# A change to a kernel

A Trainium2 kernel in Tile. Each change is traced through the code before it is run; then its result is given, and at the end why.

## The inputs

From the reference program:

~~~python
D_MODEL = 1024
BATCH = 1
SEQ = 256
DEPTH = 2
D_MIX = D_MODEL
GLA_HEADS = 4
GLA_DK = 64
GLA_DV = 128
GLA_QK = GLA_HEADS * GLA_DK
GLA_WIDTH = GLA_HEADS * GLA_DV
GLA_LOWRANK = 16
GLA_TAU = 16.0
GLA_CHUNK = 64
SSD_HEADS = 8
SSD_HEADDIM = 64
SSD_WIDTH = SSD_HEADS * SSD_HEADDIM
SSD_GROUPS = 2
SSD_STATE = 64
SSD_BC = SSD_GROUPS * SSD_STATE
SSD_CONV = 4
SSD_CONV_DIM = SSD_WIDTH + 2 * SSD_BC
SSD_CHUNK = 128
D_FF = 3584
N_EXPERTS = 8
TOP_K = 2
EPS = 1e-6
IN_SIZES = (GLA_QK, GLA_QK, GLA_WIDTH, GLA_WIDTH, GLA_LOWRANK,
            SSD_WIDTH, SSD_WIDTH, SSD_BC, SSD_BC, SSD_HEADS)
IN_SPLITS = [int(s) for s in np.cumsum(IN_SIZES)[:-1]]
D_IN_PROJ = int(sum(IN_SIZES))
kernel_name = "hybrid_gla_ssd_adaln_moe_trunk"
~~~

The reference program's inputs, by name, type and shape:

~~~text
x: float32 [1, 256, 1024]
c: float32 [1, 1024]
ada_w: float32 [2, 1024, 6144]
ada_b: float32 [2, 6144]
norm1_w: float32 [2, 1024]
w_in: float32 [2, 1024, 2840]
gla_a_w: float32 [2, 16, 256]
gla_a_b: float32 [2, 256]
gla_norm_w: float32 [2, 128]
conv_w: float32 [2, 4, 768]
conv_b: float32 [2, 768]
dt_bias: float32 [2, 8]
a_log: float32 [2, 8]
d_skip: float32 [2, 8]
ssd_norm_w: float32 [2, 512]
w_out: float32 [2, 1024, 1024]
norm2_w: float32 [2, 1024]
ffn_w_gate: float32 [1, 1024, 3584]
ffn_w_up: float32 [1, 1024, 3584]
ffn_w_down: float32 [1, 3584, 1024]
router_w: float32 [1, 1024, 8]
moe_w_gate: float32 [1, 8, 1024, 3584]
moe_w_up: float32 [1, 8, 1024, 3584]
moe_w_down: float32 [1, 8, 3584, 1024]
final_norm_w: float32 [1024]
~~~

## The kernel

This version passes the check below.

~~~python
from contextlib import ExitStack
import concourse.bass as bass
import concourse.tile as tile
from concourse import mybir
from concourse._compat import with_exitstack
F = mybir.dt.float32
R = mybir.dt.float32r
I32 = mybir.dt.int32
U32 = mybir.dt.uint32
AF = mybir.ActivationFunctionType
OP = mybir.AluOpType
AX = mybir.AxisListType
P = 128
D = 1024
DK = D // P
NL = 2
FF = 3584
FC = 512
NFC = FF // FC
NE = 8
EPS = 1e-6
HP = 1500
def dram(ap, offset, dims):
    return bass.AP(tensor=ap.tensor, offset=ap.offset + offset, ap=dims)
@with_exitstack
def trunk(ctx: ExitStack, tc: tile.TileContext, a: dict, out: bass.AP):
    nc = tc.nc
    pe, dve, act, pool, sp = nc.tensor, nc.vector, nc.scalar, nc.gpsimd, nc.sync
    const = ctx.enter_context(tc.tile_pool(name="const", bufs=1))
    wpool = ctx.enter_context(tc.tile_pool(name="wpool", bufs=3))
    main = ctx.enter_context(tc.tile_pool(name="main", bufs=1))
    psum = ctx.enter_context(tc.tile_pool(name="psum", bufs=1, space=bass.MemoryType.PSUM))
    uid = [0]
    def nm(s):
        uid[0] += 1
        return f"{s}_{uid[0]}"
    def ps_mm():
        return psum.tile([P, 512], F, name=nm("mm"), tag="mm", bufs=3)
    def ps_t():
        return psum.tile([P, 512], F, name=nm("pt"), tag="t", bufs=1)
    def ps_y():
        return psum.tile([P, 2, 512], F, name=nm("y"), tag="y", bufs=2)
    c_rows = const.tile([DK, P], F, name="c_rows")
    sp.dma_start(c_rows, a["c"].rearrange("b (k p) -> (b k) p", p=P))
    x = main.tile([P, 2, D], F, name="x")
    jp = const.tile([P, P], I32, name="jp")
    pool.iota(jp, pattern=[[1, P]], base=0, channel_multiplier=-1)
    iota_s = const.tile([P, P], F, name="iota_s")
    pool.iota(iota_s, pattern=[[1, P]], base=0, channel_multiplier=0, allow_small_or_imprecise_dtypes=True)
    ident = const.tile([P, P], F, name="ident")
    dve.tensor_scalar(ident, jp, 0.0, None, op0=OP.is_equal)
    tri = const.tile([P, P], F, name="tri")
    dve.tensor_scalar(tri, jp, 0.0, None, op0=OP.is_ge)
    stri = const.tile([P, P], F, name="stri")
    dve.tensor_scalar(stri, jp, 0.0, None, op0=OP.is_gt)
    ones = const.tile([P, P], F, name="ones")
    pool.memset(ones, 1.0)
    btri = const.tile([P, P], F, name="btri")
    dve.tensor_scalar(btri, jp, 0.0, 1.0 / 16.0, op0=OP.is_ge, op1=OP.mult)
    dve.memset(btri[0:64, 64:128], 0.0)
    bmask = const.tile([P, P], I32, name="bmask")
    dve.tensor_scalar(bmask, jp, 0.0, None, op0=OP.is_ge)
    dve.memset(bmask[0:64, 64:128], 0)
    mhalf = const.tile([P, 8], F, name="mhalf")
    pool.memset(mhalf, -0.5)
    prow = const.tile([102, P], F, name="prow")
    brow = const.tile([96, P], F, name="brow")
    act.dma_start(brow, a["ada_b"].rearrange("l (s p) -> (l s) p", p=P))
    r0 = 0
    for name, n in (("norm1_w", 16), ("norm2_w", 16), ("gla_norm_w", 2), ("ssd_norm_w", 8), ("conv_b", 12)):
        act.dma_start(prow[r0:r0 + n, :], a[name].rearrange("l (k p) -> (l k) p", p=P))
        r0 += n
    act.dma_start(prow[r0:r0 + 48, :], a["conv_w"].rearrange("l w (k p) -> (l w k) p", p=P))
    dtb = const.tile([P, 3, NL, 8], F, name="dtb")
    for i, name in enumerate(("dt_bias", "a_log", "d_skip")):
        act.dma_start(dtb[:, i], dram(a[name], 0, [[0, P], [8, NL], [1, 8]]))
    gaw = const.tile([17, NL, 256], F, name="gaw")
    act.dma_start(gaw[0:16], a["gla_a_w"].rearrange("l r d -> r l d"))
    act.dma_start(gaw[16:17], a["gla_a_b"].rearrange("l (o d) -> o l d", o=1))
    rw = const.tile([P, DK, NE], F, name="rw")
    act.dma_start(rw, a["router_w"][0].rearrange("(k p) e -> p k e", p=P))
    pt = ps_t()
    pe.transpose(pt[:, :DK], c_rows, ident[:DK, :DK])
    s_col = const.tile([P, DK], F, name="s_col")
    act.activation(s_col, pt[:, :DK], AF.Silu)
    pt = ps_t()
    pe.transpose(pt[:, :102], prow, ident[:102, :102])
    pcol = const.tile([P, 102], F, name="pcol")
    dve.tensor_copy(pcol, pt[:, :102])
    pt = ps_t()
    pe.transpose(pt[:, :96], brow, ident[:96, :96])
    bcol = const.tile([P, 2, 6, DK], F, name="bcol")
    dve.tensor_copy(bcol.rearrange("p l j k -> p (l j k)"), pt[:, :96])
    def pc(base, l, per, k):
        i = base + l * per + k
        return pcol[:, i:i + 1]
    negA = const.tile([P, NL, 8], F, name="negA")
    act.activation(negA, dtb[:, 1], AF.Exp)
    dve.tensor_scalar_mul(negA, negA, -1.0)
    mods = const.tile([P, NL, 6, DK], F, name="mods")
    wide = {}
    def hp():
        return tc.high_priority(offset=HP)
    def raw_tile(view, shape):
        r = wpool.tile([P] + shape, F, name=nm("raw"), tag="raw", bufs=6)
        sp.dma_start(r, view)
        return r
    def halves(view, shape):
        r = raw_tile(view, shape)
        n = shape[0] // 2
        for i in range(2):
            src = r[:, i * n:(i + 1) * n]
            h = wpool.tile([P, n] + shape[1:], R, name=nm("wh"), tag="wh", bufs=4)
            act.activation(h, src, AF.Copy)
            lo = wpool.tile([P, n] + shape[1:], R, name=nm("wl"), tag="wl", bufs=4)
            dve.tensor_tensor(lo, src, h.bitcast(F), op=OP.subtract)
            yield i * n, n, h, lo
    def mm3(ps, xh, xl, wh, wl, start, stop):
        pe.matmul(ps, xh, wh, start=start, stop=False)
        pe.matmul(ps, xl, wh, start=False, stop=False)
        pe.matmul(ps, xh, wl, start=False, stop=stop)
    def ada_tile(l, j, i):
        w = a["ada_w"]
        r = raw_tile(w[l, i * 256:(i + 1) * 256, j * D:(j + 1) * D].rearrange("(k p) n -> p k n", p=P), [2, D])
        if i == 0:
            wide[l, j] = main.tile([P, D], F, name=nm("acc"), tag="adaacc", bufs=1)
        acc = wide[l, j]
        for kk in range(2):
            k = 2 * i + kk
            if k == 0:
                dve.tensor_scalar(acc, r[:, kk], s_col[:, k:k + 1], None, op0=OP.mult)
            else:
                dve.scalar_tensor_tensor(acc, r[:, kk], s_col[:, k:k + 1], acc, op0=OP.mult, op1=OP.add)
        if i == 3:
            p = ps_t()
            for k in range(DK):
                pe.matmul(p[:, k:k + 1], acc[:, k * P:(k + 1) * P], ones[:, 0:1], start=True, stop=True)
            dve.tensor_tensor(mods[:, l, j], p[:, :DK], bcol[:, l, j], op=OP.add)
    ada_order = [(l, j, i) for l in range(NL) for j in range(6) for i in range(4)]
    def ada(n):
        for _ in range(n):
            if ada_order:
                ada_tile(*ada_order.pop(0))
    def row_bcast(col, row=None):
        if row is None:
            row = main.tile([P, D], F, name=nm("row"), tag="row", bufs=1)
        for hf in range(2):
            p = ps_mm()
            for k in range(4):
                kk = hf * 4 + k
                pe.matmul(p[:, k * P:(k + 1) * P], col[:, kk:kk + 1].to_broadcast([P, P]), ident,
                          start=True, stop=True)
            act.activation(row[:, hf * 512:(hf + 1) * 512], p, AF.Copy)
        return row
    def rms_scale(src, t):
        xn = main.tile([P, D], F, name=nm("xn"), tag="xn", bufs=2)
        ss = main.tile([P, 1], F, name=nm("ss"), tag="ss", bufs=2)
        act.activation(xn, src, AF.Square, accum_out=ss)
        r = main.tile([P, 1], F, name=nm("rs"), tag="rs", bufs=2)
        dve.tensor_scalar(r, ss, 1.0 / D, EPS, op0=OP.mult, op1=OP.add)
        pool.tensor_tensor(r, r, mhalf[:, 0:1], op=OP.pow)
        return xn, r
    def split_cols(dst_h, dst_l, src, k, scale, bias):
        tmp = main.tile([P, 256], F, name=nm("sct"), tag="sct", bufs=2)
        if bias is None:
            act.activation(dst_h[:, k], src, AF.Copy, scale=scale)
            dve.tensor_scalar(tmp, src, scale, None, op0=OP.mult)
        else:
            act.activation(dst_h[:, k], src, AF.Identity, scale=scale, bias=bias)
            dve.tensor_scalar(tmp, src, scale, bias, op0=OP.mult, op1=OP.add)
        dve.tensor_tensor(dst_l[:, k], tmp, dst_h[:, k].bitcast(F), op=OP.subtract)
    def new_hT():
        h = main.tile([P, DK, 256], R, name=nm("hTh"), tag="hTh")
        lo = main.tile([P, DK, 256], R, name=nm("hTl"), tag="hTl")
        return h, lo
    def norm_T(l, base, jsc, jsh):
        am = main.tile([P, DK], F, name=nm("am"), tag="am", bufs=2)
        dve.scalar_tensor_tensor(am, mods[:, l, jsc], 1.0, pcol[:, base + l * 8:base + l * 8 + 8],
                                 op0=OP.add, op1=OP.mult)
        xs = []
        for t in range(2):
            xn, r = rms_scale(x[:, t], t)
            dve.tensor_scalar(xn, x[:, t], r, None, op0=OP.mult)
            xs.append(xn)
        hh, hl = new_hT()
        for k0 in range(0, DK, 2):
            p = ps_mm()
            for k in range(2):
                for t in range(2):
                    pe.transpose(p[:, k * 256 + t * P:k * 256 + (t + 1) * P],
                                 xs[t][:, (k0 + k) * P:(k0 + k + 1) * P], ident)
            for k in range(2):
                split_cols(hh, hl, p[:, k * 256:(k + 1) * 256], k0 + k, am[:, k0 + k:k0 + k + 1],
                           mods[:, l, jsh, k0 + k:k0 + k + 1])
        return hh, hl
    def mixer(l, mp):
        zpad_att, s_pad = [], []
        for t in range(2):
            z_t = mp.tile([P, 4, P], F, name=nm("attm"), tag=f"attm{t}")
            pool.memset(z_t, 0.0)
            zpad_att.append(z_t)
        for c in range(3):
            z_t = mp.tile([P, 4, P], F, name=nm("spad"), tag=f"spad{c}")
            pool.memset(z_t, 0.0)
            s_pad.append(z_t)
        s_ssd = mp.tile([P, 512], F, name=nm("sssd"), tag="sssd")
        pool.memset(s_ssd, 0.0)
        with hp():
            hh, hl = norm_T(l, 0, 1, 0)
        W = a["w_in"][l]
        def wview(c0, c1, k0, k1):
            return W[k0 * P:k1 * P, c0:c1].rearrange("(k p) n -> p k n", p=P)
        def tok_group(pss, off, k0, n, wh, wl):
            for t in range(2):
                sl = slice(t * P, (t + 1) * P)
                for k in range(n):
                    kk = k0 + k
                    mm3(pss[t], hh[:, kk, sl], hl[:, kk, sl], wh[:, k, off:off + 512], wl[:, k, off:off + 512],
                        kk == 0, kk == 7)
        def col_group(pss, k0, n, wh, wl):
            for ct, ps in enumerate(pss):
                cs = slice(ct * P, (ct + 1) * P)
                for k in range(n):
                    kk = k0 + k
                    mm3(ps, wh[:, k, cs], wl[:, k, cs], hh[:, kk], hl[:, kk], kk == 0, kk == 7)
        pz = [ps_mm(), ps_mm()]
        palr = ps_t()
        for i in range(2):
            for k0, n, wh, wl in halves(wview(1536, 2064, 4 * i, 4 * i + 4), [4, 528]):
                col_group([palr[:, :256]], 4 * i + k0, n, wh, wl)
                tok_group(pz, 16, 4 * i + k0, n, wh, wl)
            ada(1)
        alrT = mp.tile([17, 256], F, name=nm("alrT"), tag="alrT")
        dve.memset(alrT, 1.0)
        dve.tensor_copy(alrT[0:16, :], palr[0:16, :256])
        sz = mp.tile([P, 2, 512], F, name=nm("sz"), tag="sz")
        for t in range(2):
            act.activation(sz[:, t], pz[t], AF.Silu)
        qkT = mp.tile([P, 4, 256], F, name=nm("qkT"), tag="q4", bufs=2)
        pq = [ps_y(), ps_y()]
        for i in range(2):
            for k0, n, wh, wl in halves(wview(0, 512, 4 * i, 4 * i + 4), [4, 512]):
                col_group([pq[ct // 2][:, ct % 2, :256] for ct in range(4)], 4 * i + k0, n, wh, wl)
            ada(1)
        for j in range(2):
            act.activation(qkT[:, 2 * j:2 * j + 2], pq[j][:, :, :256], AF.Copy)
        with hp():
            pl = ps_t()
            for t in range(2):
                pe.matmul(pl[:, t * 256:(t + 1) * 256], alrT[:, t * P:(t + 1) * P], gaw[:, l], start=True, stop=True)
            la = mp.tile([P, 2, 256], F, name=nm("la"), tag="a2", bufs=3)
            lf = la.rearrange("p t d -> p (t d)")
            act.activation(lf, pl, AF.Abs)
            act.activation(lf, lf, AF.Exp, scale=-1.0)
            act.activation(lf, lf, AF.Ln, bias=ones[:, 0:1])
            dve.scalar_tensor_tensor(lf, pl, 0.0, lf, op0=OP.min, op1=OP.subtract)
            pb = ps_t()
            pbv = pb.rearrange("p (d t) -> p d t", d=2)
            for dt_ in range(2):
                for t in range(2):
                    pe.matmul(pbv[:, dt_, t * P:(t + 1) * P], la[:, t, dt_ * P:(dt_ + 1) * P], btri, start=True, stop=True)
            blast = mp.tile([P, 2, 4], F, name=nm("bl"), tag="bl")
            dve.tensor_copy(blast, pbv[:, :, 63::64])
            eb = mp.tile([P, 2, 256], F, name=nm("eb"), tag="eb")
            act.activation(eb, pbv, AF.Exp)
            enb = mp.tile([P, 2, 256], F, name=nm("enb"), tag="a2", bufs=3)
            act.activation(enb, pbv, AF.Exp, scale=-1.0)
            ktl = mp.tile([P, 2, 256], F, name=nm("ktl"), tag="a2", bufs=3)
            for dt_ in range(2):
                for c in range(3):
                    cs = slice(c * 64, (c + 1) * 64)
                    act.activation(ktl[:, dt_, cs], pbv[:, dt_, cs], AF.Exp, scale=-1.0, bias=blast[:, dt_, c:c + 1])
        xin = mp.tile([P, 6, 259], F, name=nm("xin"), tag="xm", bufs=1)
        pool.memset(xin[:, :, 0:3], 0.0)
        pq = [ps_y(), ps_y()]
        for i in range(2):
            for k0, n, wh, wl in halves(wview(2064, 2576, 4 * i, 4 * i + 4), [4, 512]):
                col_group([pq[ct // 2][:, ct % 2, :256] for ct in range(4)], 4 * i + k0, n, wh, wl)
            ada(1)
        for j in range(2):
            act.activation(xin[:, 2 * j:2 * j + 2, 3:259], pq[j][:, :, :256], AF.Copy)
        pbc = ps_y()
        pdt = [ps_t(), ps_mm()]
        for k0, n, wh, wl in halves(wview(2576, 2840, 0, 8), [8, 264]):
            col_group([pbc[:, ct, :256] for ct in range(2)], k0, n, wh, wl)
            for t in range(2):
                sl = slice(t * P, (t + 1) * P)
                for k in range(n):
                    kk = k0 + k
                    mm3(pdt[t][:, :8], hh[:, kk, sl], hl[:, kk, sl], wh[:, k, 256:264], wl[:, k, 256:264],
                        kk == 0, kk == 7)
        ada(1)
        act.activation(xin[:, 4:6, 3:259], pbc[:, :, :256], AF.Copy)
        dtt = mp.tile([P, 2, 8], F, name=nm("dtt"), tag="dtt")
        dta = mp.tile([P, 2, 8], F, name=nm("dta"), tag="dta")
        for t in range(2):
            dve.tensor_tensor(dtt[:, t], pdt[t][:, :8], dtb[:, 0, l], op=OP.add)
        act.activation(dta, dtt, AF.Abs)
        act.activation(dta, dta, AF.Exp, scale=-1.0)
        act.activation(dta, dta, AF.Ln, bias=ones[:, 0:1])
        dve.scalar_tensor_tensor(dtt, dtt, 0.0, dta, op0=OP.max, op1=OP.add)
        dve.tensor_tensor(dta, dtt, negA[:, l][:, None, :].to_broadcast([P, 2, 8]), op=OP.mult)
        with hp():
            qe = mp.tile([P, 2, 256], F, name=nm("qe"), tag="qe")
            dve.scalar_tensor_tensor(qe, qkT[:, 0:2], 0.125, eb, op0=OP.mult, op1=OP.mult)
            qep = mp.tile([P, 2, 3, P], F, name=nm("qep"), tag="qep")
            pool.memset(qep, 0.0)
            for c in range(1, 4):
                o = (c % 2) * 64
                pool.tensor_copy(qep[:, :, c - 1, o:o + 64], qe[:, :, c * 64:(c + 1) * 64])
            kep = mp.tile([P, 4, 256], F, name=nm("kep"), tag="q4", bufs=2)
            pool.memset(kep, 0.0)
            for b in range(2):
                ps_ = slice(b * 64, (b + 1) * 64)
                dve.tensor_tensor(kep[ps_, b::2, :], qkT[ps_, 2:4], enb[ps_], op=OP.mult)
            dve.tensor_tensor(ktl[:, :, :192], ktl[:, :, :192], qkT[:, 2:4, :192], op=OP.mult)
            for t in range(2):
                p = ps_mm()
                for h in range(4):
                    pe.matmul(p[:, h * P:(h + 1) * P], kep[:, h, t * P:(t + 1) * P], qe[:, h // 2, t * P:(t + 1) * P],
                              start=True, stop=True)
                dve.copy_predicated(zpad_att[t], bmask[:, None, :].to_broadcast([P, 4, P]),
                                    p.rearrange("p (h i) -> p h i", h=4))
            ktt = mp.tile([P, 3, 256], F, name=nm("ktt"), tag="ktt")
            pool.memset(ktt, 0.0)
            p = ps_t()
            for t in range(2):
                n = P if t == 0 else 64
                for dt_ in range(2):
                    pe.transpose(p[:n, t * 256 + dt_ * P:t * 256 + (dt_ + 1) * P], ktl[:, dt_, t * P:t * P + n], ident)
            for c in range(3):
                o = (c % 2) * 64
                act.activation(ktt[o:o + 64, c, :], p[o:o + 64, (c // 2) * 256:(c // 2 + 1) * 256], AF.Copy)
        pv = [ps_mm(), ps_mm()]
        for i in range(2):
            for k0, n, wh, wl in halves(wview(512, 1024, 4 * i, 4 * i + 4), [4, 512]):
                tok_group(pv, 0, 4 * i + k0, n, wh, wl)
            ada(1)
        v = mp.tile([P, 2, 512], F, name=nm("v"), tag="v")
        for t in range(2):
            act.activation(v[:, t], pv[t], AF.Copy)
        with hp():
            xc = mp.tile([P, 6, 256], F, name=nm("xc"), tag="xc")
            cb, cw = 42, 54
            for ct in (4, 5, 0, 1, 2, 3):
                def w_(j):
                    return pcol[:, cw + l * 24 + j * 6 + ct:cw + l * 24 + j * 6 + ct + 1]
                dve.tensor_scalar(xc[:, ct], xin[:, ct, 0:256], w_(0), pc(cb, l, 6, ct), op0=OP.mult, op1=OP.add)
                for j in range(1, 4):
                    dve.scalar_tensor_tensor(xc[:, ct], xin[:, ct, j:j + 256], w_(j), xc[:, ct],
                                             op0=OP.mult, op1=OP.add)
            act.activation(xc[:, 4:6], xc[:, 4:6], AF.Silu)
            act.activation(xc[:, 0:4], xc[:, 0:4], AF.Silu)
            bTp = mp.tile([P, 2, 256], F, name=nm("bTp"), tag="a2", bufs=3)
            pool.memset(bTp, 0.0)
            for g in range(2):
                pool.tensor_copy(bTp[g * 64:(g + 1) * 64, g, :], xc[g * 64:(g + 1) * 64, 4, :])
            cT = xc[:, 5]
            xtok = mp.tile([P, 2, 512], F, name=nm("xtok"), tag="xtok")
            xdt = mp.tile([P, 2, 512], F, name=nm("xdt"), tag="xdt")
            for t in range(2):
                p = ps_mm()
                for ct in range(4):
                    pe.transpose(p[:, ct * P:(ct + 1) * P], xc[:, ct, t * P:(t + 1) * P], ident)
                act.activation(xtok[:, t], p, AF.Copy)
                dve.tensor_tensor(xdt[:, t].rearrange("p (h d) -> p h d", h=8),
                                  p.rearrange("p (h d) -> p h d", h=8),
                                  dtt[:, t, :, None].to_broadcast([P, 8, 64]), op=OP.mult)
            p = ps_t()
            pe.transpose(p[:, :P], xc[:, 4, 0:P], ident)
            btok = mp.tile([P, P], F, name=nm("btok"), tag="btok")
            dve.tensor_copy(btok, p[:, :P])
            pcum = ps_t()
            pe.matmul(pcum[:, :16], tri, dta.rearrange("p t h -> p (t h)"), start=True, stop=True)
            cum = mp.tile([P, 2, 8], F, name=nm("cum"), tag="cum")
            ecum = mp.tile([P, 2, 8], F, name=nm("ecum"), tag="ecum")
            pcv = pcum[:, :16].rearrange("p (t h) -> p t h", t=2)
            dve.tensor_copy(cum, pcv)
            act.activation(ecum, cum, AF.Exp)
        pg = [ps_mm(), ps_mm()]
        for i in range(2):
            for k0, n, wh, wl in halves(wview(1024, 1536, 4 * i, 4 * i + 4), [4, 512]):
                tok_group(pg, 0, 4 * i + k0, n, wh, wl)
        sg = mp.tile([P, 2, 512], F, name=nm("sg"), tag="sg")
        for t in range(2):
            act.activation(sg[:, t], pg[t], AF.Silu)
        with hp():
            mg = mp.tile([P, 2, D], F, name=nm("mg"), tag="xm", bufs=1)
            Wt = {}
            xdl = mp.tile([P, 512], F, name=nm("xdl"), tag="a2", bufs=3)
            for t in range(2):
                ts_ = slice(t * P, (t + 1) * P)
                pG = ps_mm()
                for g in range(2):
                    pe.matmul(pG[:, g * P:(g + 1) * P], bTp[:, g, ts_], xc[:, 5, ts_], start=True, stop=True)
                gm = mp.tile([P, 2, P], F, name=nm("gm"), tag="gm", bufs=1)
                dve.tensor_tensor(gm, pG[:, :256].rearrange("p (g i) -> p g i", g=2),
                                  tri[:, None, :].to_broadcast([P, 2, P]), op=OP.mult)
                pc_ = ps_y()
                pcb = pc_.rearrange("p b (h i) -> p (b h) i", h=4)
                for h in range(8):
                    pe.matmul(pcb[:, h], dta[:, t, h:h + 1].to_broadcast([P, P]), tri, start=True, stop=True)
                ee = mp.tile([P, 8, P], F, name=nm("ee"), tag="q4", bufs=2)
                for h in range(8):
                    dve.tensor_scalar(ee[:, h], pcb[:, h], cum[:, t, h:h + 1], 0.0, op0=OP.subtract, op1=OP.min)
                act.activation(ee, ee, AF.Exp)
                if t == 0:
                    dec = mp.tile([P, 8], F, name=nm("dec"), tag="dec")
                    dve.tensor_tensor(dec, pcb[:, :, 127], cum[:, 0], op=OP.subtract)
                    act.activation(dec, dec, AF.Exp)
                    dve.tensor_tensor(xdl.rearrange("p (h d) -> p h d", h=8),
                                      xdt[:, 0].rearrange("p (h d) -> p h d", h=8),
                                      dec[:, :, None].to_broadcast([P, 8, 64]), op=OP.mult)
                eev = ee.rearrange("p (g h) i -> p g h i", g=2)
                for g in range(2):
                    dve.tensor_tensor(eev[:, g], eev[:, g], gm[:, g, None, :].to_broadcast([P, 4, P]), op=OP.mult)
                Wt[t] = ee
            pst = ps_mm()
            pe.matmul(pst, btok, xdl, start=True, stop=True)
            for g in range(2):
                ps_ = slice(g * 64, (g + 1) * 64)
                act.activation(s_ssd[ps_, g * 256:(g + 1) * 256], pst[ps_, g * 256:(g + 1) * 256], AF.Copy)
            for t in range(2):
                ts_ = slice(t * P, (t + 1) * P)
                py = ps_mm()
                for h in range(8):
                    pe.matmul(py[:, h * 64:(h + 1) * 64], Wt[t][:, h], xdt[:, t, h * 64:(h + 1) * 64],
                              start=True, stop=True)
                yt = mp.tile([P, 512], F, name=nm("yt"), tag="a2", bufs=3)
                dve.tensor_tensor(yt.rearrange("p (h d) -> p h d", h=8), xtok[:, t].rearrange("p (h d) -> p h d", h=8),
                                  dtb[:, 2, l, :, None].to_broadcast([P, 8, 64]), op=OP.mult)
                dve.tensor_tensor(yt, py, yt, op=OP.add)
                if t == 1:
                    pyi = ps_mm()
                    pe.matmul(pyi, xc[:, 5, ts_], s_ssd, start=True, stop=True)
                    yi = mp.tile([P, 512], F, name=nm("yi"), tag="a2", bufs=3)
                    dve.tensor_tensor(yi.rearrange("p (h d) -> p h d", h=8), pyi.rearrange("p (h d) -> p h d", h=8),
                                      ecum[:, 1, :, None].to_broadcast([P, 8, 64]), op=OP.mult)
                    dve.tensor_tensor(yt, yt, yi, op=OP.add)
                dve.tensor_tensor(yt, yt, sz[:, t], op=OP.mult)
                ss = mp.tile([P, 1], F, name=nm("yss"), tag="yss", bufs=2)
                act.activation(mg[:, t, 512:1024], yt, AF.Square, accum_out=ss)
                dve.tensor_scalar(ss, ss, 1.0 / 512, EPS, op0=OP.mult, op1=OP.add)
                pool.tensor_tensor(ss, ss, mhalf[:, 0:1], op=OP.pow)
                dve.tensor_scalar(mg[:, t, 512:1024], yt, ss, None, op0=OP.mult)
            for c in range(3):
                t = c // 2
                p = ps_mm()
                for dt_ in range(2):
                    pe.matmul(p[:, dt_ * 256:(dt_ + 1) * 256], ktt[:, c, dt_ * P:(dt_ + 1) * P],
                              v[:, t, dt_ * 256:(dt_ + 1) * 256], start=True, stop=True)
                for dt_ in range(2):
                    for b in range(2):
                        ps_ = slice(b * 64, (b + 1) * 64)
                        src = p[ps_, dt_ * 256 + b * P:dt_ * 256 + (b + 1) * P]
                        dst = s_pad[c][ps_, 2 * dt_ + b, :]
                        if c == 0:
                            dve.tensor_copy(dst, src)
                        else:
                            dve.scalar_tensor_tensor(dst, s_pad[c - 1][ps_, 2 * dt_ + b, :],
                                                     eb[ps_, dt_, c * 64 + 63:c * 64 + 64], src,
                                                     op0=OP.mult, op1=OP.add)
            for t in range(2):
                po = ps_mm()
                pov = po.rearrange("p (h d) -> p h d", h=4)
                for h in range(4):
                    inter = [c for c in (2 * t, 2 * t + 1) if c > 0]
                    pe.matmul(pov[:, h], zpad_att[t][:, h], v[:, t, h * P:(h + 1) * P], start=True, stop=False)
                    for c in inter:
                        pe.matmul(pov[:, h], qep[:, h // 2, c - 1], s_pad[c - 1][:, h], start=False, stop=c == inter[-1])
                sq = mp.tile([P, 4, P], F, name=nm("sq"), tag="a2", bufs=3)
                so = mp.tile([P, 4], F, name=nm("so"), tag="so", bufs=2)
                act.activation(sq, pov, AF.Square)
                dve.tensor_reduce(so, sq, axis=AX.X, op=OP.add)
                dve.tensor_scalar(so, so, 1.0 / 128, EPS, op0=OP.mult, op1=OP.add)
                pool.tensor_tensor(so, so, mhalf[:, 0:4], op=OP.pow)
                mgv = mg[:, t, 0:512].rearrange("p (h d) -> p h d", h=4)
                dve.tensor_tensor(mgv, pov, so[:, :, None].to_broadcast([P, 4, P]), op=OP.mult)
                dve.tensor_tensor(mg[:, t, 0:512], mg[:, t, 0:512], sg[:, t], op=OP.mult)
            g1 = row_bcast(mods[:, l, 2])
            mh, ml = new_hT()
            for k0 in (4, 6, 0, 2):
                p = ps_mm()
                for k in range(2):
                    for t in range(2):
                        pe.transpose(p[:, k * 256 + t * P:k * 256 + (t + 1) * P],
                                     mg[:, t, (k0 + k) * P:(k0 + k + 1) * P], ident)
                for k in range(2):
                    kk = k0 + k
                    col = pc(32, l, 1, 0) if kk < 4 else pc(34, l, 4, kk - 4)
                    split_cols(mh, ml, p[:, k * 256:(k + 1) * 256], kk, col, None)
        py = [ps_y(), ps_y()]
        for ki, k0 in enumerate((4, 6, 0, 2)):
            wv = a["w_out"][l, k0 * P:(k0 + 2) * P, :].rearrange("(k p) n -> p k n", p=P)
            for k, n, wh, wl in halves(wv, [2, D]):
                for t in range(2):
                    sl = slice(t * P, (t + 1) * P)
                    for hf in range(2):
                        hs = slice(hf * 512, (hf + 1) * 512)
                        mm3(py[t][:, hf], mh[:, k0 + k, sl], ml[:, k0 + k, sl], wh[:, 0, hs], wl[:, 0, hs],
                            ki == 0 and k == 0, ki == 3 and k == 1)
            if ki < 3:
                ada(1)
        with hp():
          for t in range(2):
            tmp = main.tile([P, D], F, name=nm("rt"), tag="xn", bufs=2)
            dve.tensor_tensor(tmp, py[t].rearrange("p b n -> p (b n)"), g1, op=OP.mult)
            dve.tensor_tensor(x[:, t], x[:, t], tmp, op=OP.add)
    def glu_chunks(fp, wg, wu, wd, hh, hl, nt, ys, hook=None):
        pend = None
        n_mm = NFC * 4
        def down(c, th, tl):
            for i in range(2):
                f0 = c * FC + i * 256
                for k, n, wh, wl in halves(wd[f0:f0 + 256, :].rearrange("(k p) n -> p k n", p=P), [2, D]):
                    fs = 2 * i + k
                    for t in range(nt):
                        sl = slice(t * P, (t + 1) * P)
                        for hf in range(2):
                            hs = slice(hf * 512, (hf + 1) * 512)
                            mm3(ys[t][:, hf], th[:, fs, sl], tl[:, fs, sl], wh[:, 0, hs], wl[:, 0, hs],
                                c == 0 and fs == 0, c == NFC - 1 and fs == 3)
        def up_or_gate(w, c):
            pss = [ps_mm() for _ in range(nt)]
            for i in range(2):
                wv = w[i * 512:(i + 1) * 512, c * FC:(c + 1) * FC].rearrange("(k p) n -> p k n", p=P)
                for k0, n, wh, wl in halves(wv, [4, FC]):
                    for t in range(nt):
                        sl = slice(t * P, (t + 1) * P)
                        for k in range(n):
                            kk = 4 * i + k0 + k
                            mm3(pss[t], hh[:, kk, sl], hl[:, kk, sl], wh[:, k], wl[:, k], kk == 0, kk == 7)
            return pss
        def transp(hs):
            th = fp.tile([P, 4, nt * P], R, name=nm("fth"), tag="fth", bufs=2)
            tl = fp.tile([P, 4, nt * P], R, name=nm("ftl"), tag="ftl", bufs=2)
            for t in range(nt):
                p = ps_t()
                for k in range(4):
                    pe.transpose(p[:, k * P:(k + 1) * P], hs[t][:, k * P:(k + 1) * P], ident)
                pv = p.rearrange("p (k t) -> p k t", k=4)
                sl = slice(t * P, (t + 1) * P)
                act.activation(th[:, :, sl], pv, AF.Copy)
                dve.tensor_tensor(tl[:, :, sl], pv, th[:, :, sl].bitcast(F), op=OP.subtract)
            return th, tl
        for c in range(NFC):
            pg = up_or_gate(wg, c)
            sgs = []
            for t in range(nt):
                s = fp.tile([P, FC], F, name=nm("fsg"), tag="fsg", bufs=3)
                act.activation(s, pg[t], AF.Silu)
                sgs.append(s)
            if pend is not None:
                tt = transp(pend)
            pu = up_or_gate(wu, c)
            for t in range(nt):
                dve.tensor_tensor(sgs[t], pu[t], sgs[t], op=OP.mult)
            if pend is not None:
                down(c - 1, *tt)
            pend = sgs
            if hook:
                hook(c)
        tt = transp(pend)
        down(NFC - 1, *tt)
    def moe(mo):
        l = 1
        am = main.tile([P, DK], F, name=nm("am"), tag="am", bufs=2)
        dve.scalar_tensor_tensor(am, mods[:, l, 4], 1.0, pcol[:, 16 + l * 8:16 + l * 8 + 8], op0=OP.add, op1=OP.mult)
        arow = row_bcast(am, mo.tile([P, D], F, name="arow", tag="yh", bufs=1))
        srow = row_bcast(mods[:, l, 3], mo.tile([P, D], F, name="srow", tag="yl", bufs=1))
        hh = mo.tile([P, 2, D], R, name="hh")
        hl = mo.tile([P, 2, D], R, name="hl")
        plg = ps_t()
        for t in range(2):
            h2, r = rms_scale(x[:, t], t)
            dve.scalar_tensor_tensor(h2, x[:, t], r, arow, op0=OP.mult, op1=OP.mult)
            dve.tensor_tensor(h2, h2, srow, op=OP.add)
            h2T = mo.tile([P, DK, P], F, name=nm("h2T"), tag="xg0", bufs=2)
            p = ps_y()
            pv = p.rearrange("p b (k t) -> p (b k) t", k=4)
            for k in range(DK):
                pe.transpose(pv[:, k], h2[:, k * P:(k + 1) * P], ident)
            act.activation(h2T, pv, AF.Copy)
            act.activation(hh[:, t], h2, AF.Copy)
            dve.tensor_tensor(hl[:, t], h2, hh[:, t].bitcast(F), op=OP.subtract)
            for k in range(DK):
                pe.matmul(plg[:, t * 8:(t + 1) * 8], h2T[:, k], rw[:, k], start=k == 0, stop=k == 7)
        lg = mo.tile([P, 2, 8], F, name="lg")
        dve.tensor_copy(lg, plg[:, :16].rearrange("p (t e) -> p t e", t=2))
        mx = mo.tile([P, 2, 8], F, name="mx")
        ix = mo.tile([P, 2, 8], U32, name="ix")
        ixf = mo.tile([P, 2, 8], F, name="ixf")
        oh = mo.tile([P, 2, 2, 8], F, name="oh")
        pr = mo.tile([P, 2, 2], F, name="pr")
        m = mo.tile([P, 2, 8], F, name="m")
        gates = mo.tile([P, 2, 8], F, name="gates")
        for t in range(2):
            dve.max(mx[:, t], lg[:, t])
            dve.max_index(ix[:, t], mx[:, t], lg[:, t])
        dve.tensor_copy(ixf, ix)
        for t in range(2):
            dve.tensor_tensor(pr[:, t, 1:2], mx[:, t, 1:2], mx[:, t, 0:1], op=OP.subtract)
        act.activation(pr[:, :, 1:2], pr[:, :, 1:2], AF.Exp)
        dve.tensor_scalar(pr[:, :, 0:1], pr[:, :, 1:2], 1.0, None, op0=OP.add)
        dve.reciprocal(pr[:, :, 0:1], pr[:, :, 0:1])
        dve.tensor_tensor(pr[:, :, 1:2], pr[:, :, 1:2], pr[:, :, 0:1], op=OP.mult)
        for t in range(2):
            for j in range(2):
                dve.tensor_scalar(oh[:, t, j], iota_s[:, :8], ixf[:, t, j:j + 1], None, op0=OP.is_equal)
            dve.tensor_tensor(m[:, t], oh[:, t, 0], oh[:, t, 1], op=OP.add)
            dve.tensor_scalar(gates[:, t], oh[:, t, 0], pr[:, t, 0:1], None, op0=OP.mult)
            dve.scalar_tensor_tensor(gates[:, t], oh[:, t, 1], pr[:, t, 1:2], gates[:, t], op0=OP.mult, op1=OP.add)
        pos = mo.tile([P, 2, 8], F, name="pos")
        pp = ps_t()
        pe.matmul(pp[:, 0:8], stri, m[:, 0], start=True, stop=True)
        pe.matmul(pp[:, 8:16], stri, m[:, 1], start=True, stop=False)
        pe.matmul(pp[:, 8:16], ones, m[:, 0], start=False, stop=True)
        pe.matmul(pp[:, 16:24], ones, m[:, 0], start=True, stop=False)
        pe.matmul(pp[:, 16:24], ones, m[:, 1], start=False, stop=True)
        dve.tensor_copy(pos, pp[:, 0:16].rearrange("p (t e) -> p t e", t=2))
        cnt = mo.tile([P, 8], F, name="cnt")
        dve.tensor_copy(cnt, pp[:, 16:24])
        cmx = mo.tile([P, 1], F, name="cmx")
        dve.tensor_reduce(cmx, cnt, axis=AX.X, op=OP.max)
        cmi = mo.tile([P, 1], I32, name="cmi")
        dve.tensor_scalar(cmi, cmx, float(-P), 0.0, op0=OP.add, op1=OP.max)
        acc = mo.tile([P, 2, D], F, name="acc")
        g2 = row_bcast(mods[:, l, 5])
        fnw = mo.tile([P, D], F, name="fnw")
        pool.dma_start(fnw, dram(a["final_norm_w"], 0, [[0, P], [1, D]]))
        def gather(e, base, fp):
            pm = mo.tile([P, 2, P], R, name=nm("pm"), tag="pm", bufs=2)
            sl = mo.tile([P, 2], F, name=nm("sl"), tag="sl", bufs=2)
            dve.tensor_scalar(sl, pos[:, :, e], float(-base), None, op0=OP.add)
            for t in range(2):
                dve.tensor_scalar(pm[:, t], iota_s, sl[:, t:t + 1], m[:, t, e:e + 1], op0=OP.is_equal, op1=OP.mult)
            pT = mo.tile([P, 2, P], R, name=nm("pT"), tag="pT", bufs=2)
            p = ps_t()
            for t in range(2):
                pe.transpose(p[:, t * P:(t + 1) * P], pm[:, t].bitcast(F), ident)
            dve.tensor_copy(pT, p[:, :256].rearrange("p (t s) -> p t s", t=2))
            res = []
            for i, src in enumerate((hh, hl)):
                g = mo.tile([P, DK, P], R, name=nm("xg"), tag=f"xg{i}", bufs=2)
                for hf in range(2):
                    p = ps_mm()
                    for k in range(4):
                        kk = hf * 4 + k
                        for t in range(2):
                            pe.matmul(p[:, k * P:(k + 1) * P], src[:, t, kk * P:(kk + 1) * P], pm[:, t],
                                      start=t == 0, stop=t == 1)
                    act.activation(g[:, hf * 4:hf * 4 + 4], p.rearrange("p (k s) -> p k s", k=4), AF.Copy)
                res.append(g)
            return pT, res[0], res[1]
        def combine(e, pT, y, first):
            yh = mo.tile([P, D], R, name=nm("yh"), tag="yh")
            yl = mo.tile([P, D], R, name=nm("yl"), tag="yl")
            yv = y.rearrange("p b n -> p (b n)")
            act.activation(yh, yv, AF.Copy)
            dve.tensor_tensor(yl, yv, yh.bitcast(F), op=OP.subtract)
            for t in range(2):
                for hf in range(2):
                    hs = slice(hf * 512, (hf + 1) * 512)
                    p = ps_mm()
                    pe.matmul(p, pT[:, t], yh[:, hs], start=True, stop=False)
                    pe.matmul(p, pT[:, t], yl[:, hs], start=False, stop=True)
                    if first:
                        dve.tensor_scalar(acc[:, t, hs], p, gates[:, t, e:e + 1], None, op0=OP.mult)
                    else:
                        dve.scalar_tensor_tensor(acc[:, t, hs], p, gates[:, t, e:e + 1], acc[:, t, hs],
                                                 op0=OP.mult, op1=OP.add)
        wg, wu, wd = a["moe_w_gate"][0], a["moe_w_up"][0], a["moe_w_down"][0]
        nxt = [gather(0, 0, False)]
        prev = None
        for e in range(NE):
            cur = nxt[0]
            y = ps_y()
            def hook(c):
                if c == 1 and prev is not None:
                    combine(*prev)
                if c == 4 and e + 1 < NE:
                    nxt[0] = gather(e + 1, 0, False)
            glu_chunks(mo, wg[e], wu[e], wd[e], cur[1], cur[2], 1, [y], hook)
            prev = (e, cur[0], y, e == 0)
        combine(*prev)
        over = nc.values_load(cmi[0:1, 0:1], min_val=0, max_val=P)
        with tc.If(over > 0):
            for e in range(NE):
                pT, gh, gl = gather(e, P, False)
                y = ps_y()
                glu_chunks(mo, wg[e], wu[e], wd[e], gh, gl, 1, [y])
                combine(e, pT, y, False)
        for t in range(2):
            for hf in range(2):
                hs = slice(hf * 512, (hf + 1) * 512)
                dve.tensor_tensor(acc[:, t, hs], acc[:, t, hs], g2[:, hs], op=OP.mult)
                dve.tensor_tensor(x[:, t, hs], x[:, t, hs], acc[:, t, hs], op=OP.add)
            xn, r = rms_scale(x[:, t], t)
            dve.scalar_tensor_tensor(xn, x[:, t], r, fnw, op0=OP.mult, op1=OP.mult)
            sp.dma_start(out[0, t * P:(t + 1) * P, :], xn)
    ada(4)
    for t in range(2):
        sp.dma_start(x[:, t, :], a["x"][0, t * P:(t + 1) * P, :])
    ada(4)
    with tc.tile_pool(name="mix0", bufs=1) as mp:
        mixer(0, mp)
    with hp():
        hh, hl = norm_T(0, 16, 4, 3)
    ys = [ps_y(), ps_y()]
    def dhook(c):
        ada(4)
    with tc.tile_pool(name="ffn", bufs=1) as fp:
        glu_chunks(fp, a["ffn_w_gate"][0], a["ffn_w_up"][0], a["ffn_w_down"][0], hh, hl, 2, ys, dhook)
    with hp():
        g2 = row_bcast(mods[:, 0, 5])
        for t in range(2):
            tmp = main.tile([P, D], F, name=nm("xn"), tag="xn", bufs=2)
            dve.tensor_tensor(tmp, ys[t].rearrange("p b n -> p (b n)"), g2, op=OP.mult)
            dve.tensor_tensor(x[:, t], x[:, t], tmp, op=OP.add)
    with tc.tile_pool(name="mix1", bufs=1) as mp:
        mixer(1, mp)
    ada(99)
    with tc.tile_pool(name="moe", bufs=1) as mo:
        moe(mo)
_INS = ["x", "c", "ada_w", "ada_b", "norm1_w", "w_in", "gla_a_w", "gla_a_b", "gla_norm_w", "conv_w", "conv_b",
        "dt_bias", "a_log", "d_skip", "ssd_norm_w", "w_out", "norm2_w", "ffn_w_gate", "ffn_w_up", "ffn_w_down",
        "router_w", "moe_w_gate", "moe_w_up", "moe_w_down", "final_norm_w"]
def kernel(**inputs):
    import numpy as np
    import concourse.bacc as bacc
    from concourse.bass_utils import run_bass_kernel_spmd
    nc = bacc.Bacc("TRN2", target_bir_lowering=False, num_devices=1)
    arrays, aps = {}, {}
    for name in _INS:
        v = np.ascontiguousarray(inputs[name])
        arrays["in_" + name] = v
        aps[name] = nc.dram_tensor("in_" + name, v.shape, mybir.dt.from_np(v.dtype), kind="ExternalInput").ap()
    o = nc.dram_tensor("out_0", (1, 256, D), F, kind="ExternalOutput").ap()
    with tile.TileContext(nc) as tc:
        trunk(tc, aps, o)
    r = run_bass_kernel_spmd(nc, [arrays], core_ids=[0])
    return r.results[0]["out_0"]
~~~

## The check

Each version is built for the chip and then run in the instruction-level simulator with its race detector on. The run must end, and the outputs must be finite and agree with the reference within bounds. A version can fail by a data race, a semaphore race, a deadlock, NaN or inf, wrong values, a read of memory that it has not written, or a refusal by the build. The simulator fills memory that was never written with NaN and refuses most reads of bytes that still belong to an earlier tile. Tile gives a tile its slot at its first write; tiles of one tag take their slots in the order in which the code first writes them, while other ready work may be reordered; a deadlock over slots is found when the kernel is built.

## Change 1, to the kernel above

~~~diff
--- before.py
+++ after.py
@@ -43,6 +43,8 @@
     c_rows = const.tile([DK, P], F, name="c_rows")
     sp.dma_start(c_rows, a["c"].rearrange("b (k p) -> (b k) p", p=P))
     x = main.tile([P, 2, D], F, name="x")
+    for t in range(2):
+        act.dma_start(x[:, t, :], a["x"][0, t * P:(t + 1) * P, :])
     jp = const.tile([P, P], I32, name="jp")
     pool.iota(jp, pattern=[[1, P]], base=0, channel_multiplier=-1)
     iota_s = const.tile([P, P], F, name="iota_s")
@@ -65,20 +67,20 @@
     pool.memset(mhalf, -0.5)
     prow = const.tile([102, P], F, name="prow")
     brow = const.tile([96, P], F, name="brow")
-    act.dma_start(brow, a["ada_b"].rearrange("l (s p) -> (l s) p", p=P))
+    pool.dma_start(brow, a["ada_b"].rearrange("l (s p) -> (l s) p", p=P))
     r0 = 0
     for name, n in (("norm1_w", 16), ("norm2_w", 16), ("gla_norm_w", 2), ("ssd_norm_w", 8), ("conv_b", 12)):
-        act.dma_start(prow[r0:r0 + n, :], a[name].rearrange("l (k p) -> (l k) p", p=P))
+        pool.dma_start(prow[r0:r0 + n, :], a[name].rearrange("l (k p) -> (l k) p", p=P))
         r0 += n
-    act.dma_start(prow[r0:r0 + 48, :], a["conv_w"].rearrange("l w (k p) -> (l w k) p", p=P))
+    pool.dma_start(prow[r0:r0 + 48, :], a["conv_w"].rearrange("l w (k p) -> (l w k) p", p=P))
     dtb = const.tile([P, 3, NL, 8], F, name="dtb")
     for i, name in enumerate(("dt_bias", "a_log", "d_skip")):
-        act.dma_start(dtb[:, i], dram(a[name], 0, [[0, P], [8, NL], [1, 8]]))
+        pool.dma_start(dtb[:, i], dram(a[name], 0, [[0, P], [8, NL], [1, 8]]))
     gaw = const.tile([17, NL, 256], F, name="gaw")
-    act.dma_start(gaw[0:16], a["gla_a_w"].rearrange("l r d -> r l d"))
-    act.dma_start(gaw[16:17], a["gla_a_b"].rearrange("l (o d) -> o l d", o=1))
+    pool.dma_start(gaw[0:16], a["gla_a_w"].rearrange("l r d -> r l d"))
+    pool.dma_start(gaw[16:17], a["gla_a_b"].rearrange("l (o d) -> o l d", o=1))
     rw = const.tile([P, DK, NE], F, name="rw")
-    act.dma_start(rw, a["router_w"][0].rearrange("(k p) e -> p k e", p=P))
+    pool.dma_start(rw, a["router_w"][0].rearrange("(k p) e -> p k e", p=P))
     pt = ps_t()
     pe.transpose(pt[:, :DK], c_rows, ident[:DK, :DK])
     s_col = const.tile([P, DK], F, name="s_col")
@@ -94,9 +96,6 @@
     def pc(base, l, per, k):
         i = base + l * per + k
         return pcol[:, i:i + 1]
-    negA = const.tile([P, NL, 8], F, name="negA")
-    act.activation(negA, dtb[:, 1], AF.Exp)
-    dve.tensor_scalar_mul(negA, negA, -1.0)
     mods = const.tile([P, NL, 6, DK], F, name="mods")
     wide = {}
     def hp():
@@ -136,7 +135,26 @@
             for k in range(DK):
                 pe.matmul(p[:, k:k + 1], acc[:, k * P:(k + 1) * P], ones[:, 0:1], start=True, stop=True)
             dve.tensor_tensor(mods[:, l, j], p[:, :DK], bcol[:, l, j], op=OP.add)
-    ada_order = [(l, j, i) for l in range(NL) for j in range(6) for i in range(4)]
+    def ada_half(l, j, hf):
+        w = a["ada_w"]
+        if hf == 0:
+            wide[l, j] = main.tile([P, 2, 512], F, name=nm("acch"), tag=("adaacc", "row")[j], bufs=1)
+        acc = wide[l, j][:, hf]
+        c0 = j * D + hf * 512
+        for i in range(2):
+            r = raw_tile(w[l, i * 512:(i + 1) * 512, c0:c0 + 512].rearrange("(k p) n -> p k n", p=P), [4, 512])
+            for kk in range(4):
+                k = 4 * i + kk
+                if k == 0:
+                    dve.tensor_scalar(acc, r[:, kk], s_col[:, k:k + 1], None, op0=OP.mult)
+                else:
+                    dve.scalar_tensor_tensor(acc, r[:, kk], s_col[:, k:k + 1], acc, op0=OP.mult, op1=OP.add)
+        p = ps_t()
+        for k in range(4):
+            pe.matmul(p[:, k:k + 1], acc[:, k * P:(k + 1) * P], ones[:, 0:1], start=True, stop=True)
+        ks = slice(4 * hf, 4 * hf + 4)
+        dve.tensor_tensor(mods[:, l, j, ks], p[:, :4], bcol[:, l, j, ks], op=OP.add)
+    ada_order = [(l, j, i) for l in range(NL) for j in range(6) for i in range(4)][8:]
     def ada(n):
         for _ in range(n):
             if ada_order:
@@ -164,35 +182,37 @@
         tmp = main.tile([P, 256], F, name=nm("sct"), tag="sct", bufs=2)
         if bias is None:
             act.activation(dst_h[:, k], src, AF.Copy, scale=scale)
-            dve.tensor_scalar(tmp, src, scale, None, op0=OP.mult)
+            act.activation(tmp, src, AF.Copy, scale=scale)
         else:
             act.activation(dst_h[:, k], src, AF.Identity, scale=scale, bias=bias)
-            dve.tensor_scalar(tmp, src, scale, bias, op0=OP.mult, op1=OP.add)
+            act.activation(tmp, src, AF.Identity, scale=scale, bias=bias)
         dve.tensor_tensor(dst_l[:, k], tmp, dst_h[:, k].bitcast(F), op=OP.subtract)
     def new_hT():
         h = main.tile([P, DK, 256], R, name=nm("hTh"), tag="hTh")
         lo = main.tile([P, DK, 256], R, name=nm("hTl"), tag="hTl")
         return h, lo
-    def norm_T(l, base, jsc, jsh):
-        am = main.tile([P, DK], F, name=nm("am"), tag="am", bufs=2)
-        dve.scalar_tensor_tensor(am, mods[:, l, jsc], 1.0, pcol[:, base + l * 8:base + l * 8 + 8],
-                                 op0=OP.add, op1=OP.mult)
+    def norm_x():
         xs = []
         for t in range(2):
             xn, r = rms_scale(x[:, t], t)
             dve.tensor_scalar(xn, x[:, t], r, None, op0=OP.mult)
             xs.append(xn)
-        hh, hl = new_hT()
-        for k0 in range(0, DK, 2):
+        return xs
+    def norm_T(xs, hh, hl, l, base, jsc, jsh, hf):
+        am = main.tile([P, 4], F, name=nm("amh"), tag="amh", bufs=2)
+        b0 = base + l * 8 + 4 * hf
+        dve.scalar_tensor_tensor(am, mods[:, l, jsc, 4 * hf:4 * hf + 4], 1.0, pcol[:, b0:b0 + 4],
+                                 op0=OP.add, op1=OP.mult)
+        for k0 in range(4 * hf, 4 * hf + 4, 2):
             p = ps_mm()
             for k in range(2):
                 for t in range(2):
                     pe.transpose(p[:, k * 256 + t * P:k * 256 + (t + 1) * P],
                                  xs[t][:, (k0 + k) * P:(k0 + k + 1) * P], ident)
             for k in range(2):
-                split_cols(hh, hl, p[:, k * 256:(k + 1) * 256], k0 + k, am[:, k0 + k:k0 + k + 1],
-                           mods[:, l, jsh, k0 + k:k0 + k + 1])
-        return hh, hl
+                kk = k0 + k
+                split_cols(hh, hl, p[:, k * 256:(k + 1) * 256], kk, am[:, kk - 4 * hf:kk - 4 * hf + 1],
+                           mods[:, l, jsh, kk:kk + 1])
     def mixer(l, mp):
         zpad_att, s_pad = [], []
         for t in range(2):
@@ -205,8 +225,6 @@
             s_pad.append(z_t)
         s_ssd = mp.tile([P, 512], F, name=nm("sssd"), tag="sssd")
         pool.memset(s_ssd, 0.0)
-        with hp():
-            hh, hl = norm_T(l, 0, 1, 0)
         W = a["w_in"][l]
         def wview(c0, c1, k0, k1):
             return W[k0 * P:k1 * P, c0:c1].rearrange("(k p) n -> p k n", p=P)
@@ -223,13 +241,25 @@
                 for k in range(n):
                     kk = k0 + k
                     mm3(ps, wh[:, k, cs], wl[:, k, cs], hh[:, kk], hl[:, kk], kk == 0, kk == 7)
+        with hp():
+            xs = norm_x()
+            hh, hl = new_hT()
         pz = [ps_mm(), ps_mm()]
         palr = ps_t()
+        pq = [ps_y(), ps_y()]
         for i in range(2):
+            if l == 0:
+                with hp():
+                    ada_half(0, 0, i)
+                    ada_half(0, 1, i)
+            with hp():
+                norm_T(xs, hh, hl, l, 0, 1, 0, i)
             for k0, n, wh, wl in halves(wview(1536, 2064, 4 * i, 4 * i + 4), [4, 528]):
                 col_group([palr[:, :256]], 4 * i + k0, n, wh, wl)
                 tok_group(pz, 16, 4 * i + k0, n, wh, wl)
-            ada(1)
+            for k0, n, wh, wl in halves(wview(0, 512, 4 * i, 4 * i + 4), [4, 512]):
+                col_group([pq[ct // 2][:, ct % 2, :256] for ct in range(4)], 4 * i + k0, n, wh, wl)
+        ada(2)
         alrT = mp.tile([17, 256], F, name=nm("alrT"), tag="alrT")
         dve.memset(alrT, 1.0)
         dve.tensor_copy(alrT[0:16, :], palr[0:16, :256])
@@ -237,11 +267,6 @@
         for t in range(2):
             act.activation(sz[:, t], pz[t], AF.Silu)
         qkT = mp.tile([P, 4, 256], F, name=nm("qkT"), tag="q4", bufs=2)
-        pq = [ps_y(), ps_y()]
-        for i in range(2):
-            for k0, n, wh, wl in halves(wview(0, 512, 4 * i, 4 * i + 4), [4, 512]):
-                col_group([pq[ct // 2][:, ct % 2, :256] for ct in range(4)], 4 * i + k0, n, wh, wl)
-            ada(1)
         for j in range(2):
             act.activation(qkT[:, 2 * j:2 * j + 2], pq[j][:, :, :256], AF.Copy)
         with hp():
@@ -295,11 +320,14 @@
         dta = mp.tile([P, 2, 8], F, name=nm("dta"), tag="dta")
         for t in range(2):
             dve.tensor_tensor(dtt[:, t], pdt[t][:, :8], dtb[:, 0, l], op=OP.add)
+        negA = mp.tile([P, 8], F, name=nm("negA"), tag="negA")
+        act.activation(negA, dtb[:, 1, l], AF.Exp)
+        dve.tensor_scalar_mul(negA, negA, -1.0)
         act.activation(dta, dtt, AF.Abs)
         act.activation(dta, dta, AF.Exp, scale=-1.0)
         act.activation(dta, dta, AF.Ln, bias=ones[:, 0:1])
         dve.scalar_tensor_tensor(dtt, dtt, 0.0, dta, op0=OP.max, op1=OP.add)
-        dve.tensor_tensor(dta, dtt, negA[:, l][:, None, :].to_broadcast([P, 2, 8]), op=OP.mult)
+        dve.tensor_tensor(dta, dtt, negA[:, None, :].to_broadcast([P, 2, 8]), op=OP.mult)
         with hp():
             qe = mp.tile([P, 2, 256], F, name=nm("qe"), tag="qe")
             dve.scalar_tensor_tensor(qe, qkT[:, 0:2], 0.125, eb, op0=OP.mult, op1=OP.mult)
@@ -345,7 +373,7 @@
             for ct in (4, 5, 0, 1, 2, 3):
                 def w_(j):
                     return pcol[:, cw + l * 24 + j * 6 + ct:cw + l * 24 + j * 6 + ct + 1]
-                dve.tensor_scalar(xc[:, ct], xin[:, ct, 0:256], w_(0), pc(cb, l, 6, ct), op0=OP.mult, op1=OP.add)
+                act.activation(xc[:, ct], xin[:, ct, 0:256], AF.Identity, scale=w_(0), bias=pc(cb, l, 6, ct))
                 for j in range(1, 4):
                     dve.scalar_tensor_tensor(xc[:, ct], xin[:, ct, j:j + 256], w_(j), xc[:, ct],
                                              op0=OP.mult, op1=OP.add)
@@ -402,8 +430,8 @@
                     pe.matmul(pcb[:, h], dta[:, t, h:h + 1].to_broadcast([P, P]), tri, start=True, stop=True)
                 ee = mp.tile([P, 8, P], F, name=nm("ee"), tag="q4", bufs=2)
                 for h in range(8):
-                    dve.tensor_scalar(ee[:, h], pcb[:, h], cum[:, t, h:h + 1], 0.0, op0=OP.subtract, op1=OP.min)
-                act.activation(ee, ee, AF.Exp)
+                    act.activation(ee[:, h], pcb[:, h], AF.Relu, scale=-1.0, bias=cum[:, t, h:h + 1])
+                act.activation(ee, ee, AF.Exp, scale=-1.0)
                 if t == 0:
                     dec = mp.tile([P, 8], F, name=nm("dec"), tag="dec")
                     dve.tensor_tensor(dec, pcb[:, :, 127], cum[:, 0], op=OP.subtract)
@@ -698,14 +726,13 @@
             xn, r = rms_scale(x[:, t], t)
             dve.scalar_tensor_tensor(xn, x[:, t], r, fnw, op0=OP.mult, op1=OP.mult)
             sp.dma_start(out[0, t * P:(t + 1) * P, :], xn)
-    ada(4)
-    for t in range(2):
-        sp.dma_start(x[:, t, :], a["x"][0, t * P:(t + 1) * P, :])
-    ada(4)
     with tc.tile_pool(name="mix0", bufs=1) as mp:
         mixer(0, mp)
     with hp():
-        hh, hl = norm_T(0, 16, 4, 3)
+        xs = norm_x()
+        hh, hl = new_hT()
+        for i in range(2):
+            norm_T(xs, hh, hl, 0, 16, 4, 3, i)
     ys = [ps_y(), ps_y()]
     def dhook(c):
         ada(4)
~~~

### Trace

1. The diff, hunk by hunk.
- The `x` loads move to the top, onto `act`.
- The small parameter loads (`brow`, `prow`, `dtb`, `gaw`, `rw`) move from `act` to `pool`.
- The global `negA` is removed.
- `ada_half` is new. It uses SBUF tags "adaacc" and "row", "raw", and PSUM tag "t" through `ps_t()`. `ada_order` loses its first 8 entries.
- `split_cols` writes `tmp` on `act` instead of `dve`.
- `norm_T` splits into `norm_x` and a per-half `norm_T`, with tag "amh" and `ps_mm()` inside.
- In `mixer`, `pz` (tag "mm"), `palr` (tag "t") and `pq` (tag "y") are created before a loop over `i`. That loop now calls `ada_half`, `norm_T`, and both weight groups. `ada(2)` follows.
- The old `pq` loop is removed.
- `negA` is made per layer in `mp`.
- The first conv tap moves to `act` as Identity with pointer scale and bias.
- `ee` becomes Relu, then Exp with scale -1.
- The two opening `ada(4)` calls go. The FFN norm calls the split functions.

2. PSUM budget. "mm" takes 3 banks, "t" takes 1, and "y" takes 2 × 2 = 4, for 8 in total. No tag or `bufs` value changes, so the space stays at 8 banks. What changes is which tiles are alive together.

3. Tag "t", with `bufs=1`, in `mixer(0, mp)`. The question is whether a second "t" tile is first written while `palr` holds the only slot. The code order of writes decides it.
- Trip i = 0: `ada_half(0, 0, 0)` takes `p = ps_t()`, writes `p[:, 0:4]`, and its last reader is `dve.tensor_tensor(mods[:, l, j, ks], p[:, :4], ...)` with ks = 0:4. That tile is then released. `ada_half(0, 1, 0)` does the same. `palr` has not been written yet, so it holds no slot, and both calls go through.
- Still i = 0: `col_group([palr[:, :256]], 4 * i + k0, n, wh, wl)` runs kk = 0..3, starting the group at kk = 0. This is the first write of `palr`, which now owns the single slot.
- `palr` is released only after its last accessor, `dve.tensor_copy(alrT[0:16, :], palr[0:16, :256])`. That line comes after the loop and needs the matmuls of kk = 4..7.
- Trip i = 1: `ada_half(0, 0, 1)` takes a new `p = ps_t()`. Its first write `pe.matmul(p[:, k:k + 1], acc[...], ones[:, 0:1], ...)` comes after that of `palr` in code order, so it must wait until `palr` is released.

4. Can `palr` finish without that tile? The chain runs backwards from `palr`.
- The kk = 4..7 matmuls into `palr` read `hh[:, kk]` and `hl[:, kk]`.
- Those are written by `split_cols` in `norm_T(xs, hh, hl, 0, 0, 1, 0, 1)`.
- That call reads `am`, made from `mods[:, 0, 1, 4:8]`, and the bias `mods[:, 0, 0, kk:kk + 1]` for kk = 4..7.
- Those columns of `mods` are written only by `ada_half(0, 0, 1)` and `ada_half(0, 1, 1)`, from the new "t" tiles. `ada_order[8:]` begins at (0, 2, 0), so `ada_tile` never writes j = 0 or j = 1 of layer 0.

The new `p` waits on the release of `palr`. The release waits on kk = 4..7, which wait on `hh[:, 4:8]`, which wait on `mods[:, 0, 0, 4:8]`, which waits on `p`. The rule on first-write order within a tag forbids moving the half-1 `p` ahead of `palr`, even under `hp()`. The cycle holds on every schedule.

5. How the old code avoided it. The removed `ada(1)` in this loop ran entries (0, 2, 0) and (0, 2, 1). `ada_tile` calls `ps_t()` only under `if i == 3`, so no "t" tile was written while `palr` was open. All of `hh` was also complete before `palr` began. The change removes both conditions for layer 0.

6. Tag "mm", `bufs=3`. Is there a second cycle through `norm_T`?
- i = 0: `norm_T` writes two tiles (k0 = 0, 2), each released after its `split_cols`. Then `pz[0]` and `pz[1]` are first written and hold two slots.
- i = 1: the tiles for k0 = 4 and k0 = 6 use the third slot one after the other. Their readers do not depend on `pz`.

One free slot is enough, so this tag adds no cycle of its own. In layer 1, where `ada_half` is skipped, the loop runs through on this count.

7. Tag "y", `bufs=2`. Both `pq` tiles are held over the loop, and nothing inside it calls `ps_y()`. The next pair is first written after `act.activation(qkT[...], pq[j]...)` in code order. No cycle arises here.

8. SBUF tags in `ada_half`. `wide[0, 0]` in "adaacc" and `wide[0, 1]` in "row" are [P, 2, 512] fp32, 4 KiB each, the same size as the existing [P, D] tiles. Separate tags let both stay alive over both halves. The next "adaacc" tile, from `ada(2)`, needs `wide[0, 0]` released, which sits behind the cycle of step 4. The "raw" tiles of [4, 512] are 8 KiB, under the 8448 bytes of [4, 528].

9. The `ada` count. The calls in mixer 0 are 2 + 2 + 1 + 2 + 3 = 10 entries, as before (2 + 2 + 2 + 1 + 2 + 3 = 12 in the old code with both `ada(1)` loops).
- The old total was 12, covering j = 2, 3 and 4 of layer 0. The diff removes two `ada(1)` lines, each run twice, so four entries, and adds `ada(2)`.
- The new total is 10, which reaches only (0, 4, 1).
- `norm_T(xs, hh, hl, 0, 16, 4, 3, i)` then reads `mods[:, 0, 4]`, which is written at (0, 4, 3), later in `dhook`.

That is a read of bytes not yet written, a second fault. It would be met only at run time, after mixer 0. `g1` needs (0, 2, 3), which is done by entry 4 and is in time.

10. The remaining hunks.
- Relu(cum − pcb) followed by Exp with scale -1 equals exp(min(pcb − cum, 0)), the same value as before. ScalarE may read PSUM.
- Identity with pointer scale and bias gives x·w + b, matching the old tap.
- `negA` as [P, 8] from `dtb[:, 1, l]` is written before its broadcast read.
- The `pool` DMAs are plain fp32 DRAM-to-SBUF copies with no transpose, which is legal from GpSimd.
- `am[:, kk - 4 * hf]` runs 0..3 for both halves, inside [P, 4].
- `xs` holds both "xn" slots until the half-1 transposes, and no other "xn" tile is written in between.

11. Weighing. Two faults are found. The slot cycle on tag "t" between `palr` and the `ps_t()` of `ada_half(0, 0, 1)` is certain, and a deadlock over slots is found when the kernel is built. The unwritten read of `mods[:, 0, 4]` could appear only in a run, which is never reached. The forecast is a deadlock reported at build.

Verdict before the run: it deadlocks (chance of passing: 2 in 100).

### Result

The version deadlocked.

~~~text
DeadlockException: Deadlock detected!
Tile pt_50_341 (needed by I-342, InstMatmult from kernel.py::154) is waiting for a slot of tag 't' of pool 'psum' (bufs=1); all of that tag's slots are held by pt_20_156.
Tile mm_58_380 (needed by I-381, InstMatmult from kernel.py::210) is waiting for a slot of tag 'mm' of pool 'psum' (bufs=3); all of that tag's slots are held by mm_18_154, mm_19_155, mm_55_367.
Tile acc_72_499 (needed by I-500, InstTensorScalarPtr from kernel.py::130) is waiting for a slot of tag 'adaacc' of pool 'main' (bufs=1); all of that tag's slots are held by acch_23_159.
Tile wh_88_547 (needed by I-548, InstActivation from kernel.py::113) is waiting for a slot of tag 'wh' of pool 'wpool' (bufs=4); all of that tag's slots are held by wh_62_395, wh_64_417, wh_67_441, wh_69_469.
Tile raw_103_684 (needed by I-685, InstDMACopy from kernel.py::105) is waiting for a slot of tag 'raw' of pool 'wpool' (bufs=6); all of that tag's slots are held by raw_71_497, raw_73_502, raw_87_545, raw_92_603, raw_93_607, raw_98_665.
If the tiles on a line above must be live at the same time, raise bufs= for their tag or give some of them another tag.
  line 766, in kernel: with tile.TileContext(nc) as tc:
~~~

## Trying a fix

Steps 3 and 4 found this fault: `pt_50_341` is the half-1 tile of `ada_half`, and `pt_20_156` is `palr`. The half tiles need a tag with a spare slot: "mm" keeps one beside `pz`. Step 9's count, two entries short, needs `ada(4)`.

~~~diff
--- before.py
+++ after.py
@@ -150,5 +150,5 @@
                 else:
                     dve.scalar_tensor_tensor(acc, r[:, kk], s_col[:, k:k + 1], acc, op0=OP.mult, op1=OP.add)
-        p = ps_t()
+        p = ps_mm()
         for k in range(4):
             pe.matmul(p[:, k:k + 1], acc[:, k * P:(k + 1) * P], ones[:, 0:1], start=True, stop=True)
@@ -260,5 +260,5 @@
             for k0, n, wh, wl in halves(wview(0, 512, 4 * i, 4 * i + 4), [4, 512]):
                 col_group([pq[ct // 2][:, ct % 2, :256] for ct in range(4)], 4 * i + k0, n, wh, wl)
-        ada(2)
+        ada(4)
         alrT = mp.tile([17, 256], F, name=nm("alrT"), tag="alrT")
         dve.memset(alrT, 1.0)
~~~

In half 1 the two `ada_half` tiles and the two of `norm_T` pass one after another through the third "mm" slot, and none depends on `pz`. Mixer 0 now runs 12 entries, through (0, 4, 3), and `dhook` the last 28. The "t" tile of (0, 2, 3) waits for `palr`, which does not need it. PSUM stays at 8 banks; SBUF sums to about 211840 of about 212800 bytes, tight but enough. A hidden fault elsewhere is the main risk. Chance of passing: 88 in 100.

The patched version passed the check.

The run passes, so it confirms that the cycle is gone; the two edits were not run apart, so neither is proven alone, and the patched version was not run on a chip. The patch cures the fault. By the same rule, calling both half-1 `ada_half` before the first write of `palr` would also break the cycle; that version was not run.

## Why change 1 failed

The rule is Tile's: a tile holds its slot from first write to last access, and tiles of one tag are first written in code order.

The second fault's rule is that a read of `mods` must follow, in code order, the `ada` entry that writes it.

On a chip. The build stops while the instructions are being ordered, so no program exists and nothing reaches a chip.

The trace in hindsight. Steps 3 and 4 decided it, and the message names that pair. The "mm" wait is downstream of the cycle, consistent with step 6.

Step 9 is false in "10 entries, as before": the old count was 2 + 2 + 2 + 1 + 2 + 3 = 12, as the step itself then states.

Its second fault stands by count: 10 entries end at (0, 4, 1), before `mods[:, 0, 4]` is written. That read was not run. The patched version lacks this fault: `ada(4)` gives 4 + 2 + 1 + 2 + 3 = 12.

To carry over. When work is moved between the first write and the last access of a tile, in a loop or not, list every tile of that tag first written there, and count those that must be alive together against `bufs`. If one must wait for the held slot, check whether any access that the holder still has to make depends on it, directly or through other tiles.
